# A change to a kernel

A Trainium2 kernel in raw Bass. Each change is traced through the code before it is run; then its result is given, and at the end why.

## The inputs

From the reference program:

~~~python
D_MODEL = 1024
BATCH = 1
SEQ = 256
DEPTH = 1
M_HEADS = 4
M_HEAD_DIM = 128
M_WIDTH = M_HEADS * M_HEAD_DIM
M_CONV = 4
M_CHUNK = 64
A_HEADS = 8
A_HEAD_DIM = 64
A_WIDTH = A_HEADS * A_HEAD_DIM
MOBA_BLOCK = 256
MOBA_TOPK = 3
Q_BLOCK = 64
ROPE_THETA = 10000.0
D_FF = ((8 * D_MODEL + 3 * 256 - 1) // (3 * 256)) * 256
N_MOD = 6
IN_SPLITS = (M_WIDTH, M_WIDTH, M_WIDTH, M_WIDTH, M_HEADS, M_HEADS, A_WIDTH, A_WIDTH, A_WIDTH, D_MODEL, D_MODEL)
D_IN = 4 * M_WIDTH + 2 * M_HEADS + 3 * A_WIDTH + 2 * D_MODEL
F_GATE_OFFSET = 4 * M_WIDTH + M_HEADS
RMS_EPS = 1e-6
POOL_WINDOWS = (2, 4, 8, 16)
N_POOL_GROUPS = len(POOL_WINDOWS)
POOL_GROUP_DIM = D_MODEL // 8
POOL_WIDTH = N_POOL_GROUPS * POOL_GROUP_DIM
SSD_WIDTH = D_MODEL
SSD_HEAD_DIM = 64
SSD_HEADS = SSD_WIDTH // SSD_HEAD_DIM
SSD_GROUPS = 2
HEADS_PER_GROUP = SSD_HEADS // SSD_GROUPS
SSD_STATE = 128
SSD_CONV = 4
SSD_CHUNK = 128
CONV_DIM = SSD_WIDTH + 2 * SSD_GROUPS * SSD_STATE
PEER_HEADS = 8
D_KEY = 256
def setup_inputs(seed=0):
    out = dict(first_inputs(seed))
    for name, value in second_inputs(seed + 1).items():
        if name != "x":
            out[name + "_2"] = value
    return out
def setup_inputs(seed=0):
    import zlib
    import numpy as np
    out = dict(_drawn_inputs(seed))
    spreads = {}
    factors = {'ada_b': 2.704,
     'norm1_g': 8.0,
     'norm2_g': 7.099,
     'conv_b': 64.0,
     'm_norm_g': 8.0,
     'norm_mix_2': 6.003,
     'norm_ffn_2': 22.064,
     'pool_b_2': 8.0,
     'pool_scale_2': 3.61,
     'conv_b_2': 21.836,
     'd_skip_2': 200.0,
     'ssd_norm_2': 36.118,
     'norm_final_2': 25.711}
    for name, (base, spread) in spreads.items():
        noise = np.random.default_rng([zlib.crc32(name.encode()), seed]).standard_normal(out[name].shape)
        drawn = base * np.exp(spread * noise) if base else spread * noise
        out[name] = jnp.asarray(drawn.astype(out[name].dtype))
    for name, factor in factors.items():
        out[name] = (out[name] * factor).astype(out[name].dtype)
    return out
~~~

## The kernel

This version passes the check below. Parts that the changes do not touch are left out, as marked.

~~~python
from contextlib import ExitStack, contextmanager
import concourse.bass as bass
from concourse import mybir
F32 = mybir.dt.float32
F32R = mybir.dt.float32r
I32 = mybir.dt.int32
U32 = mybir.dt.uint32
ALU = mybir.AluOpType
ACT = mybir.ActivationFunctionType
AX = mybir.AxisListType
P = 128
T = 256
NT = T // P
D = 1024
KC = D // P
MH, MD = 4, 128
# ... lines 17 to 27 left out
QH, NK, TOPK = 8, 128, 16
EPS = 1e-6
# ... lines 30 to 52 left out
RING_A = (("tok_v", 4), ("gates", 1), ("mixers", 40), ("ssq2", 1), ("gate", 22),
          ("ssq_both", 1), ("win2_z", 8), ("ssd_decay", 20), ("x_scale", 1), ("ssq_ssd", 1), ("ssq_ffn", 1), ("query", 16),
          ("experts", 128), ("ssq_final", 1))
RING_D = (("ssq1", 1), ("tok_qk", 4), ("qk", 8), ("gate_cols", 1), ("attn_scores", 8), ("m_decay", 4), ("m_scores", 4),
# ... lines 57 to 72 left out
A_AT, D_AT = starts(RING_A), starts(RING_D)
BESIDE_Z = {8: ("qkT", 0), 9: ("qkT", 2), 10: ("qkT", 4), 11: ("qkT", 6), 17: ("probsT", 0), 18: ("probsT", 2),
            19: ("probsT", 4), 20: ("probsT", 6), 21: ("attn", 0), 22: ("attn", 2)}
MIXER_BANKS = {}
# ... lines 77 to 93 left out
    before = {c: c.n for c in per}
# ... lines 95 to 101 left out
class Own:
    def __init__(self, eng, sem):
        self.eng, self.sem, self.count = eng, sem, Count()
    def __call__(self, ins):
        ins.then_inc(self.sem, 1)
        self.count.n += 1
        self.eng.wait_ge(self.sem, self.count.value())
class Fill:
    def __init__(self, pe, psum, ready, drained):
        self.pe, self.psum, self.ready, self.drained, self.count = pe, psum, ready, drained, Count()
    def bank(self):
        n = self.count.n
        self.count.n += 1
        assert n >= BANKS or self.count.loop is None
        if n >= BANKS:
            self.pe.wait_ge(self.drained, self.count.value(BANKS))
        return self.psum[:, n % BANKS, :]
    def full(self, ins):
        ins.then_inc(self.ready, 1)
class Empty:
    def __init__(self, eng, psum, ready, drained):
        self.eng, self.psum, self.ready, self.drained, self.count = eng, psum, ready, drained, Count()
    def bank(self):
        n = self.count.n
        self.count.n += 1
        self.eng.wait_ge(self.ready, self.count.value())
        return self.psum[:, n % BANKS, :]
    def free(self, ins, settle=False):
        ins.then_inc(self.drained, 1)
        if settle:
            self.eng.wait_ge(self.drained, self.count.value())
def two_mixers_program(nc, x, c, c_2, pos, cols_in, bias_tok, pool_w, keys, ada, ada2, gates, tok, feat, proj,
                       wout, gateup, down, dt, win2, wout2, query, expert_down, expert_up, out):
    with ExitStack() as ctx:
# ... lines 136 to 138 left out
        def sem(name):
            if name not in sems:
                sems[name] = ctx.enter_context(nc.semaphore(name))
            return sems[name]
        psA = ctx.enter_context(nc.psum_tensor("psA", [P, BANKS, 512], F32))
# ... lines 144 to 166 left out
        eps = sb("eps", [P, 1])
# ... lines 168 to 187 left out
        ADA_SLOTS = 4
# ... lines 189 to 196 left out
        c_banks = psA[:, 2:4, :].rearrange("p b n -> p (b n)")
# ... lines 198 to 201 left out
        xn = temp(KC, T)
# ... lines 203 to 209 left out
        nd = part(arena, ADA_SLOTS * D + 2 * D, NT * MH, MD + 1)
        TOKS_AT = ADA_SLOTS * D + 2 * D + 2048 + Z_N * T
# ... lines 212 to 214 left out
        yaT = part(arena, TOKS_AT, 4, T)
        ymT = part(arena, TOKS_AT + 1024, MH, T)
        PROBS_AT = TOKS_AT + 2048 + 1024 + NT * MH * (MD + 1) + 2048 + 2048 + 2048
        y_hi, y_lo = split_in("y", PROBS_AT - 2048, 8)
# ... lines 219 to 224 left out
        after = ADA_SLOTS * D + 2 * D
# ... lines 226 to 266 left out
        m_cols = part(small, 0, 2, MH, NT)
# ... lines 268 to 271 left out
        m_stat = part(small, 80, 5, NT * MH)
# ... lines 273 to 310 left out
        def sel(h, heads):
            return ident[0:heads, h:h + 1].broadcast_to([heads, P])
# ... lines 313 to 315 left out
        a_ready, a_drained = sem("a_ready"), sem("a_drained")
        d_ready, d_drained = sem("d_ready"), sem("d_drained")
        block = ctx.enter_context(nc.Block())
        @block.sync
        def _(sp):
# ... lines 321 to 324 left out
            sp.dma_start(c_row[:, 0, :], c.broadcast_to([P, D])).then_inc(sem("c_in"), 16)
            sp.dma_start(bias_rows[0:TOK_BLOCKS, 0:512], bias_tok[:, :]).then_inc(sem("bias_in"), 16)
            units, adas = Count(), Count()
# ... lines 328 to 337 left out
            def load_ada(src):
                n = adas.n
                adas.n += 1
                if n >= ADA_SLOTS:
                    sp.wait_ge(ada_used, adas.value(ADA_SLOTS))
                sp.dma_start(ada_ring[:, n % ADA_SLOTS, :], src).then_inc(ada_full[n % ADA_SLOTS], 16)
            def stream(src, n, beside=None):
                turns, rest = divmod(n, 4)
                with repeat(sp, turns, {units: 4, adas: 4} if beside else {units: 4}) as i:
                    for j in range(4):
                        load(src(i * 4 + j))
                        if beside:
                            load_ada(beside(i * 4 + j))
                for j in range(turns * 4, n):
                    load(src(j))
            tok_chunks = tok.rearrange("(b q) p n -> p b q n", b=TOK_BLOCKS)
            for kc in range(KC):
                load_ada(ada[kc])
                load_ada(ada[KC + kc])
                load(tok_chunks[:, 0:2, kc // 2, kc % 2 * 512:kc % 2 * 512 + 512], 512)
                if kc % 2 == 0:
# ... lines 359 to 366 stand in the diff
                    load_ada(ada[adas.n])
                if u == 12:
# ... lines 369 to 385 stand in the diff
                    if j % 2 == 1:
                        load_ada(ada2[i * 4 + j // 2])
                    if j % 4 == 3:
                        load_ada(ada2[i * 2 + (j // 4 + 20)])
            stream(lambda u: down[u], 8, lambda u: ada[u + 40])
            stream(lambda u: down[u + 8], 8, lambda u: ada2[u + 30])
            for j in range(6):
                load(down[16 + j])
                if j < 2:
                    load_ada(ada2[38 + j])
            load(dt[0])
            stream(lambda u: win2[u], 24)
            sp.wait_ge(d_drained, D_AT["down"] + 4)
# ... lines 399 to 401 left out
            for u in range(16):
                load(query[u])
                if u % 2 == 1:
                    load_ada(ada2[u // 2 + 40])
# ... lines 406 to 412 left out
        def _(pool):
# ... lines 414 to 425 left out
            def lower_weights(n_units):
                for _ in range(2 * n_units):
# ... lines 428 to 450 left out
        def _(act):
            A = Empty(act, psA, a_ready, a_drained)
# ... lines 453 to 458 left out
            nc.scalar.copy(bias_hi[rows, :], bias_rows[rows, 0:512]).then_inc(sem("bias_hi"), 1)
# ... lines 460 to 463 left out
            def split_half():
# ... lines 465 to 471 left out
                nc.scalar.copy(w_hi[:, n % SLOTS * HALF:(n % SLOTS + 1) * HALF],
                               raw[:, n % 8 * HALF:(n % 8 + 1) * HALF]).then_inc(hi_ready, 1)
            def split(n_units=1):
                for _ in range(2 * n_units):
                    split_half()
            def table_of_roots():
                nc.scalar.activation(one_root, eps[:, 0:1], ACT.Sqrt)
# ... lines 479 to 485 left out
            def roots_of(name):
                if name == "ssq_both":
# ... lines 488 to 491 left out
                    nc.scalar.activation(roots[:, 0, :], sums[:, 0, :], ACT.Sqrt,
                                         bias=eps[:, 0:1]).then_inc(sem("x_roots"), 1)
                    nc.scalar.activation(roots[:, 1, :], sums[:, 1, :], ACT.Sqrt,
                                         bias=eps_both).then_inc(sem("roots"), 1)
                else:
                    A.free(nc.scalar.activation(rms[:, :], A.bank()[:, 0:T], ACT.Sqrt, bias=eps[:, 0:1]))
            def norm_modulated(name, sq, shifts, ready=None):
# ... lines 499 to 501 left out
                for j in range(KC):
                    norm_modulated.n += 1
                    act.wait_ge(sem("xn_ready"), norm_modulated.n)
                    nc.scalar.activation(h_hi[:, j, :], sq[:, j, :], ACT.Identity, bias=shifts[:, j:j + 1],
# ... lines 506 to 508 left out
            for k in range(KC // 2):
                act.wait_ge(sem(f"x_in{k // 2}"), 16)
                nc.scalar.activation(xn[:, 2 * k:2 * k + 2, :], xT[:, 2 * k:2 * k + 2, :], ACT.Square,
# ... lines 512 to 514 left out
            def c_to_banks():
                for k in range(2):
                    nc.scalar.copy(c_banks[:, k * 512:(k + 1) * 512],
                                   c_row[:, 0, k * 512:(k + 1) * 512]).then_inc(sem("c_banks"), 1)
            c_to_banks()
            act.wait_ge(d_ready, D_AT["ssq1"] + 1)
            nc.scalar.activation(rms[:, :], psD[:, D_AT["ssq1"] % BANKS, 0:T], ACT.Sqrt,
                                 bias=eps[:, 0:1]).then_inc(d_drained, 1)
            act.wait_ge(sem("angles"), 1)
            nc.scalar.activation(trig[:, 0:2, :, :], trig[:, 0:2, :, :], ACT.Sin).then_inc(sem("trig"), 1)
            def first_h(j):
                act.wait_ge(ada_used, 2 * j + 2)
                nc.scalar.activation(scale_cols[:, 0, j:j + 1], mods[:, 0, KC + j:KC + j + 1], ACT.Identity,
                                     bias=scale_b[:, j:j + 1], scale=col("norm1", j))
                own(nc.scalar.activation(mods[:, 0, j:j + 1], mods[:, 0, j:j + 1], ACT.Identity,
                                         bias=col("ada_b", j), scale=1.0))
                act.wait_ge(sem("x_inverted"), j + 1)
                own(nc.scalar.activation(xn[:, j, :], xn[:, j, :], ACT.Identity, bias=mods[:, 0, j:j + 1],
                                         scale=scale_cols[:, 0, j:j + 1]))
                nc.scalar.copy(h_hi[:, j, :], xn[:, j, :]).then_inc(sem("h_hi"), 1)
# ... lines 535 to 541 left out
            def log1p_exp(k, between=None):
                n = MH if k == 0 else SH
# ... lines 544 to 550 left out
            for t in range(NT):
                A.free(nc.scalar.copy(v_tok[:, t, :], A.bank()))
            split(5)
            for t in range(NT):
                A.free(nc.scalar.copy(v_ext[:, t, :, 0:MD], A.bank().rearrange("p (h d) -> p h d", h=MH)))
            A.count.n += 1
            def qk_bias(j):
                split(1)
                at = D_AT["qk"] + j
                act.wait_ge(d_ready, at + 1)
                b = psD[:, at % BANKS, :]
                nc.scalar.activation(b[:, T:2 * T], b[:, 0:T], ACT.Identity,
                                     bias=col("b_feat", j)).then_inc(sem("qk_biased"), 1)
# ... lines 564 to 569 left out
            nc.scalar.activation(r_e[0:MH, :], r_t[0:MH, :], ACT.Exp, scale=-1.0).then_inc(sem("exp_m"), 1)
            qk_bias(7)
            def m_silu(first):
                for j in range(first, first + 4):
                    act.wait_ge(d_drained, D_AT["qk"] + j + 1)
                    nc.scalar.activation(convT[:, j, :], convT[:, j, :], ACT.Silu,
                                         bias=col("conv_b", j)).then_inc(sem("m_qk"), 1)
            def softmax_exp(first):
                act.wait_ge(sem("nmx"), first // 4 + 1)
                for h in range(first, first + 2):
                    for t in range(NT):
                        p = probs[:, h, 0:P] if t == 0 else probs[:, h, P:3 * P]
                        k = h * NT + t
                        nc.scalar.activation(p, p, ACT.Exp, bias=nmx[:, k:k + 1], scale=AD ** -0.5,
                                             accum_out=sums[:, k:k + 1]).then_inc(sem("exps"), 1)
            def m_decay_exp(first):
                for h in range(first, first + 2):
                    act.wait_ge(sem("m_args"), h + 1)
                    for t in range(NT):
                        a = mw[:, h, 0:T] if t == 0 else mw[:, h, T:3 * P]
                        nc.scalar.activation(a, a, ACT.Exp, bias=m_cols[:, 0, h, t:t + 1]).then_inc(sem("m_w"), 1)
            def z_sigmoid(a, b):
                act.wait_ge(a_drained, MIXER_BANKS["z", b - 1] + 1)
# ... lines 593 to 609 stand in the diff
                                            bias=col("b_feat", u)))
                if u in BESIDE_Z:
                    step, first = BESIDE_Z[u]
                    for j in range(first, first + 2):
                        b = A.bank()
                        if step == "qkT":
                            A.free(nc.scalar.copy(qkT[:, j % 2, j // 2, :], b[:, 0:T]))
# ... lines 617 to 633 stand in the diff
            def upper_m(j):
                act.wait_ge(sem("merged"), j + 1)
                nc.scalar.copy(h_hi[:, j, :], mT[:, j, :]).then_inc(sem("m_hi"), 1)
            for j in range(KC):
                split(1)
                if j >= 1:
# ... lines 640 to 643 left out
            for j in range(KC):
                if j < KC - 1:
                    split(1)
                square(xT[:, :, :], xn, j, 1, (d_drained, D_AT["wout"] + j + 1), "x_squared")
            split(1)
            norm_modulated("ssq2", xn, mods[:, 0, 3 * KC:4 * KC])
            def f_upper(j):
                act.wait_ge(d_drained, j + (D_AT["up"] + 1))
                nc.scalar.copy(f_hi[:, j, :], fT[:, j, :]).then_inc(sem("f_hi"), 1)
            def gate(j):
                split(2)
                A.free(nc.scalar.activation(fT[:, j, :], A.bank()[:, 0:T], ACT.Silu))
# ... lines 656 to 664 left out
            for at, n, src in ((0, T, mask_st[:, :]), (T, P, mask_st[:, 0:P])):
                nc.scalar.copy(mask_r[:, at:at + n], src).then_inc(sem("decay_consts"), 1)
            nc.scalar.copy(ident_r, ident[:, :]).then_inc(sem("decay_consts"), 1)
            for at in (0, P, 2 * P):
                nc.scalar.copy(u_rows[0:LOW_ROWS + SH, at:at + P],
# ... lines 670 to 675 left out
            squares(xT[:, :, :], xn2, lambda k: (d_drained, D_AT["down"] + k + 1))
# ... lines 677 to 683 left out
            def xbc_silu(j):
                act.wait_ge(d_drained, D_AT["xbc"] + j + 1)
                nc.scalar.activation(xbcT[:, j, :], xbcT[:, j, :], ACT.Silu,
                                     bias=col("conv_b2", j)).then_inc(sem("xbc"), 1)
# ... lines 688 to 691 left out
            for at, n in ((0, 0), (T, P)):
                nc.scalar.copy(u_rows[0:SH, at:at + T - n], r_u[0:SH, n:T]).then_inc(sem("u_upper"), 1)
# ... lines 694 to 697 left out
            for j in range(KC):
                if j < KC - 1:
                    split(1)
                A.free(nc.scalar.activation(z2T[:, Z2_Z + j, :], A.bank()[:, 0:T], ACT.Silu))
# ... lines 702 to 704 left out
            act.wait_ge(d_drained, D_AT["dt_cols"] + 1)
            for h in range(SH):
                if h % 2 == 0 and h // 2 < NPOOL:
                    A.free(nc.scalar.copy(z2T[:, Z2_POOL + h // 2, :], A.bank()[:, 0:T]))
                if h >= 4:
                    act.wait_ge(d_ready, D_AT["ssd"] + (h - 4) // 2 + 1)
                b = A.bank()
                nc.scalar.activation(ssd_w[:, h % 4, 0:T], b[:, 0:T], ACT.Exp, bias=s_cols[:, 0, 0, h:h + 1])
                A.free(nc.scalar.activation(ssd_w[:, h % 4, T:3 * P], b[:, T:3 * P], ACT.Exp,
                                            bias=s_cols[:, 0, 1, h:h + 1]))
                if h % 2 == 1 and h // 2 < NPOOL:
                    split(1)
            def upper_mix(j):
                nc.scalar.copy(mix_hi[:, j, :], mixT[:, j, :]).then_inc(sem("mix_hi"), 1)
            def upper_pool():
                for j in range(NPOOL):
                    act.wait_ge(d_drained, D_AT["pool"] + j + 1)
# ... lines 722 to 726 left out
            nc.scalar.activation(rms[:, :], A.bank()[:, 0:T], ACT.Sqrt, bias=eps[:, 0:1]).then_inc(sem("y_roots"), 1)
# ... lines 728 to 735 left out
            squares(xT[:, :, :], xn2, lambda k: (d_drained, D_AT["wout2"] + k + 1))
# ... lines 737 to 739 left out
            for j in range(2 * QH):
                split(1)
                b = A.bank()
                if j >= 4:
                    act.wait_ge(d_ready, D_AT["scores"] + j - 4 + 1)
                A.free(nc.scalar.copy(xn2[:, j % 4, :], b[:, 0:T]))
            act.wait_ge(d_drained, D_AT["scores"] + 2 * QH)
# ... lines 747 to 763 left out
            for j in range(P - LATE + EARLY, P, 2):
                nc.scalar.copy(arena[:, j * T:(j + 2) * T],
                               ones[:, :].unsqueeze(1).broadcast_to([P, 4, P])).then_inc(sem("last_ones"), 1)
# ... lines 767 to 773 left out
            def u_upper(j, slot):
                nc.scalar.copy(u_hi[:, slot, :], U[:, j, :]).then_inc(sem("u_hi"), 1)
# ... lines 776 to 780 left out
            act.wait_ge(a_drained, A_AT["experts"] + P)
# ... lines 782 to 788 left out
            for h in range(2):
                act.wait_ge(sem("y_banks"), 2 * h + 1)
                nc.scalar.copy(y_tok[:, 0, h * HALF:(h + 1) * HALF], psA[:, 2 * h, :]).then_inc(sem("y_first"), 1)
# ... lines 792 to 794 left out
        def _(dve):
            Dr = Empty(dve, psD, d_ready, d_drained)
# ... lines 797 to 799 left out
            V.memset(eps[:, :], EPS).then_inc(sem("eps_set"), 1)
# ... lines 801 to 804 left out
            def ada_block(which, j, c=None):
                n = ada_n.n
                ada_n.n += 1
                s = n % ADA_SLOTS
                at = 16 * (n // ADA_SLOTS + 1)
                dve.wait_ge(ada_full[s], at if ada_n.loop is None else ada_n.loop * 4 + at)
                V.scalar_tensor_tensor(out=ada_ring[:, s, :], in0=ada_ring[:, s, :], scalar=1.0,
                                       in1=c_row[:, which, :] if c is None else c, op0=ALU.mult, op1=ALU.mult,
                                       accum_out=mods[:, which, bass.ds(j, 1)]).then_inc(ada_used, 1)
# ... lines 814 to 834 left out
            def inverse_root(name):
                if name != "ssq_both":
                    dve.wait_ge(*((sem("y_roots"), 1) if name == "ssq_ssd" else (a_drained, A_AT[name] + 1)))
                    own(V.reciprocal(rinv[:, :], rms[:, :]))
# ... lines 839 to 847 left out
            def norm_modulated(name, xn_, gain, shift):
# ... lines 849 to 860 left out
                if name == "ssq_both":
                    dve.sem_inc(a_drained, 1)
# ... lines 863 to 890 left out
            for k in range(2):
                dve.wait_ge(sem("x_squares"), 2 * k + 2)
                own(V.tensor_tensor(xn[:, 4 * k:4 * k + 2, :], xn[:, 4 * k:4 * k + 2, :],
                                    xn[:, 4 * k + 2:4 * k + 4, :], ALU.add))
            own(V.tensor_tensor(xn[:, 0:2, :], xn[:, 0:2, :], xn[:, 4:6, :], ALU.add))
            V.tensor_tensor(xn[:, 0, :], xn[:, 0, :], xn[:, 1, :], ALU.add).then_inc(sem("x_sums"), 1)
            def inverted(j):
                V.tensor_tensor(xn[:, j, :], xT[:, j, :], rinv[:, :], ALU.mult).then_inc(sem("x_inverted"), 1)
            def first_h_lo(j):
                dve.wait_ge(sem("h_hi"), j + 1)
                lower(h_lo[:, j, :], xn[:, j, :], h_hi[:, j, :], "h_lo")
            dve.wait_ge(sem("c_banks"), 2)
            for j in range(KC):
                ada_block(0, j, c_banks)
                if j == 0:
                    dve.wait_ge(d_drained, D_AT["ssq1"] + 1)
                    own(V.reciprocal(rinv[:, :], rms[:, :]))
# ... lines 908 to 910 left out
                ada_block(0, KC + j, c_banks)
# ... lines 912 to 917 left out
            for b in range(2):
                for t in range(NT):
                    bank = Dr.bank()
                    turned = bank.rearrange("p (g d) -> p g d", d=32)
                    dst = toks[:, t, b * 512:(b + 1) * 512]
                    cos, sin = [trig[:, z, t, :].unsqueeze(1).broadcast_to([P, 16, 32]) for z in range(2)]
                    V.tensor_tensor(dst.rearrange("p (g d) -> p g d", d=32), turned, cos, ALU.mult)
                    own(V.tensor_tensor(turned, turned, sin, ALU.mult))
                    d, s = [v.rearrange("p (h z d) -> p z h d", z=2, d=32) for v in (dst, bank)]
# ... lines 927 to 932 stand in the diff
            own(V.tensor_scalar(r_f[0:MH, :], b[32:32 + MH, 0:T], col("b_f", parts=MH), None, ALU.add))
            dve.sem_inc(a_drained, 1)
            def log1p_exp(k, n, beside=None):
                V.scalar_tensor_tensor(out=r_abs[0:n, :], in0=r_f[0:n, :], scalar=-1.0, in1=r_f[0:n, :],
                                       op0=ALU.mult, op1=ALU.max).then_inc(sem("row_abs"), 1)
# ... lines 938 to 944 left out
                own(V.reciprocal(r_abs[0:n, :], r_u[0:n, :]))
# ... lines 946 to 948 left out
            def conv_pair(j, dst, weights, at, biased=None):
# ... lines 950 to 956 left out
                for back in range(CONV):
                    for k in range(2):
                        tap = cols[:, w + (j + k) * CONV + CONV - 1 - back:w + (j + k) * CONV + CONV - back]
                        if back == 0:
                            ins = V.tensor_scalar(dst[:, j + k, :], banks[k], tap, None, ALU.mult)
                        else:
                            dve.wait_ge(own.sem, own.count.value(1 if back < CONV - 1 else 1 - k))
                            ins = V.scalar_tensor_tensor(out=dst[:, j + k, back:T], in0=banks[k][:, 0:T - back],
                                                         scalar=tap, in1=dst[:, j + k, back:T],
                                                         op0=ALU.mult, op1=ALU.add)
                        if back < CONV - 1:
                            ins.then_inc(own.sem, 1)
                            own.count.n += 1
                        else:
                            Dr.free(ins)
            def conv_qk(j):
                conv_pair(j, convT, "conv_w", T, sem("qk_biased"))
            log1p_exp(0, MH, lambda: conv_qk(0))
            conv_qk(2)
            R = slice(0, MH)
# ... lines 977 to 986 left out
            Dr.free(V.tensor_copy(m_cols.rearrange("p k h t -> p k t h"),
                                  b[:, 0:16].rearrange("p (k t h) -> p k t h", k=2, t=NT)), settle=True)
            dve.sem_inc(sem("m_cols"), 1)
            for h in range(AH):
                b = Dr.bank()
                own(V.tensor_tensor_reduce(probs[:, h, 0:P], b[:, 0:P], mask_ts[:, P:T], 1.0, LOWEST,
                                           ALU.add, ALU.max, mx[:, 2 * h:2 * h + 1]))
# ... lines 994 to 1000 stand in the diff
            for h in range(MH):
                b = Dr.bank()
                V.tensor_tensor(mw[:, h, T:3 * P], b[:, P:T], mask_st[:, 0:P], ALU.add)
# ... lines 1004 to 1010 stand in the diff
                for t in range(NT):
                    p = probs[:, h, 0:P] if t == 0 else probs[:, h, P:3 * P]
                    k = h * NT + t
                    V.tensor_scalar(p, p, rsums[:, k:k + 1], None, ALU.mult).then_inc(sem("probs"), 1)
            for h in range(MH):
# ... lines 1016 to 1053 stand in the diff
            dve.wait_ge(sem("sig_ready"), 4)
            dve.wait_ge(sem("c_banks"), 4)
            for j in range(KC):
                Dr.free(V.tensor_tensor(mT[:, j, :], Dr.bank()[:, 0:T], zT[:, Z_GA + j, :], ALU.mult))
                Dr.free(V.tensor_tensor(xn[:, j, :], Dr.bank()[:, 0:T], zT[:, Z_GB + j, :], ALU.mult), settle=True)
# ... lines 1059 to 1066 stand in the diff
            def residual(j, bank, gate_col):
                return V.scalar_tensor_tensor(out=xT[:, j, :], in0=bank, scalar=gate_col[:, j:j + 1],
                                              in1=xT[:, j, :], op0=ALU.mult, op1=ALU.add)
            def residual_all(gate_col):
                for k in range(BANKS):
                    b = Dr.bank()
                    residual(2 * k, b[:, 0:T], gate_col)
                    Dr.free(residual(2 * k + 1, b[:, T:2 * T], gate_col), settle=True)
            def add_square(j):
                dve.wait_ge(sem("x_squared"), j + 1)
                V.tensor_tensor(xn[:, 0, :], xn[:, 0, :], xn[:, j, :], ALU.add).then_inc(sem("x_added"), 1)
                dve.wait_ge(sem("x_added"), j)
            for j in range(KC):
                if j == 6:
                    ada_bias(0, 3, 5, "ada_b", 40)
# ... lines 1082 to 1089 stand in the diff
                    lows.n = 2 * DVE_FIRST
                    dve.wait_ge(lo_ready, lows.n)
                    lower_weights()
            lower_weights()
            norm_modulated("ssq2", xn, scale_cols[:, 1, :], mods[:, 0, 3 * KC:4 * KC])
            both = both_w.rearrange("p k c -> p c k")
            own(V.memset(both[:, 0, :], 1.0))
            own(V.tensor_tensor(both[:, 1, :], col("normf", 0, KC), col("normf", 0, KC), ALU.mult))
            V.tensor_scalar(both[:, 1, :], both[:, 1, :], EPS, None, ALU.add).then_inc(sem("both_w"), 1)
# ... lines 1099 to 1101 left out
            def up_chunk(j, behind=True):
                b = Dr.bank()
                dve.wait_ge(a_drained, j + (A_AT["gate"] + 1))
                Dr.free(V.tensor_tensor(fT[:, j, :], b[:, 0:T], fT[:, j, :], ALU.mult))
# ... lines 1106 to 1108 left out
            for j in range(FC):
                lower_weights()
                if 2 <= j:
                    ada_block(1, j - 2)
                lower_weights()
                up_chunk(j, j > 0)
                if j >= 2 and j % 2 == 1:
                    ada_block(1, j // 2 + 19)
# ... lines 1117 to 1119 left out
            for j in range(20):
                if j < 18:
                    ada_block(*((0, j + 40) if j < 8 else (1, j + 22)))
# ... lines 1123 to 1134 left out
            Dr.free(V.tensor_scalar(r_f[S, :], Dr.bank()[S, 0:T], col("dt_bias", parts=SH), None, ALU.add),
                    settle=True)
# ... lines 1137 to 1155 left out
            own(V.reciprocal(inv_t[:, 0, :], inv_t[:, 1, :]))
            b = Dr.bank()
            V.tensor_scalar(s_cols[:, 0, :, :].rearrange("p t h -> p (t h)"), b[:, 0:2 * SH], -1.0, None, ALU.mult)
            Dr.free(V.tensor_copy(s_cols[:, 1, :, :].rearrange("p t h -> p (t h)"), b[:, 2 * SH:4 * SH]), settle=True)
            for j in range(4):
                t, side = divmod(j, 2)
                heads = slice(side * SH // 2, (side + 1) * SH // 2)
                Dr.free(V.tensor_tensor(
                    xs_tok[:, t, side * 512:(side + 1) * 512].rearrange("p (h d) -> p h d", d=SP),
                    Dr.bank().rearrange("p (h d) -> p h d", d=SP),
                    s_cols[:, 1, t, heads].unsqueeze(2).broadcast_to([P, SH // 2, SP]), ALU.mult))
            for g in range(SG):
                Dr.free(V.tensor_copy(cbT[:, g, :], Dr.bank()[:, 0:3 * P]), settle=True)
            def ssd_weights(j):
                g = j // (KC // SG)
                dve.wait_ge(a_drained, decay_bank(2 * j + 1) + 1)
                w = ssd_w[:, j % 2 * 2:j % 2 * 2 + 2, :]
                V.tensor_tensor(w, w, cbT[:, g, :].unsqueeze(1).broadcast_to([P, 2, 3 * P]),
                                ALU.mult).then_inc(sem("ssd_w"), 1)
            def ssd_out(j):
                Dr.free(V.scalar_tensor_tensor(out=mixT[:, NPOOL + j, :], in0=xbcT[:, j, :], scalar=col("d_skip", j),
                                               in1=Dr.bank()[:, 0:T], op0=ALU.mult, op1=ALU.add), settle=True)
# ... lines 1178 to 1180 left out
            def pool_sums(g):
                if g == 0:
                    dve.wait_ge(a_drained, pool_bank(NPOOL - 1) + 1)
# ... lines 1184 to 1224 left out
            dve.sem_inc(a_drained, 2)
            residual_all(mods[:, 1, 2 * KC:3 * KC])
            norm_modulated("ssq_ffn", xn2, scale_cols[:, 1, :], mods[:, 1, 3 * KC:4 * KC])
            for j in range(2 * QH):
                Dr.free(V.tensor_copy(scores[:, :, j, :], Dr.bank()[:, 0:NT * NK].rearrange("p (t n) -> p t n", t=NT)),
                        settle=j == 2 * QH - 1)
# ... lines 1231 to 1234 left out
            def step(fn):
                for t in range(NT):
                    dve.wait_ge(own.sem, own.count.value(1))
                    dve.sem_inc(sem("top_steps"), 1)
# ... lines 1239 to 1304 left out
            def multiply_late(j):
# ... lines 1306 to 1309 left out
                V.tensor_tensor(U[:, j, :], b[:, T:2 * T], U[:, j, :], ALU.mult).then_inc(a_drained, 1)
                dve.wait_ge(a_drained, late_n.value() + (A_AT["experts"] + P - LATE))
            one_hots(0)
            dve.wait_ge(a_drained, A_AT["experts"] + P - LATE)
# ... lines 1314 to 1353 left out
        def _(pe):
            A = Fill(pe, psA, a_ready, a_drained)
            Dr = Fill(pe, psD, d_ready, d_drained)
# ... lines 1357 to 1365 left out
            def begun(ins):
                if halves.n > 1:
                    ins.then_inc(half_used, 1)
# ... lines 1369 to 1462 left out
            def tok_bank(R, block):
                b = R.bank()
                rows = slice(0, TOK_BLOCKS)
                for part_ in (bias_hi, bias_lo):
                    mm(b, block_r[rows, block:block + 1].broadcast_to([TOK_BLOCKS, P]), part_[rows, :],
# ... lines 1468 to 1471 left out
            banks = [[tok_bank(A, 2) for _ in range(NT)]]
            banks = [[tok_bank(Dr, 0) for _ in range(NT)], [tok_bank(Dr, 1)]] + banks
            pe.wait_ge(sem("x_sums"), 1)
            Dr.full(mm(ssq_bank[:, 0:T], ones[:, :], xn[:, 0, :], start=True, stop=True))
# ... lines 1476 to 1488 left out
            banks.append([tok_bank(A, 3) for _ in range(NT)])
# ... lines 1490 to 1492 left out
            columns(Dr, 2 * MH, h_parts, ends=False)
            def gate_cols():
                pe.wait_ge(sem("exp_m"), 1)
                b = Dr.bank()
                for k, src in ((0, r_i), (1, r_e)):
                    for t in range(NT):
                        at = (k * NT + t) * MH
                        last = nc.tensor.transpose(b[:, at:at + MH], src[0:MH, t * P:(t + 1) * P],
                                                   ident[0:MH, 0:MH])
                Dr.full(last)
            def turn_qk(j):
                pe.wait_ge(d_drained, D_AT["tok_qk"] + 2 * NT)
# ... lines 1505 to 1510 left out
            def attn_scores(h):
                pe.wait_ge(a_drained, MIXER_BANKS["qkT", 2 * (h // 2) + 1] + 1)
# ... lines 1513 to 1517 left out
            def m_decay(h):
                pe.wait_ge(sem("neg_m"), 1)
                b = Dr.bank()
                Dr.full(mm(b[:, 0:T], sel(h, MH), r_f[0:MH, :], start=True, stop=True))
            def m_scores(h):
                pe.wait_ge(sem("m_qk"), 2 * MH)
                q, k = convT[:, h, :], convT[:, MH + h, :]
# ... lines 1525 to 1533 left out
            def attn_out(pr):
                b = A.bank()
                for z in range(2):
                    h = 2 * pr + z
                    pe.wait_ge(a_drained, MIXER_BANKS["probsT", h] + 1)
# ... lines 1539 to 1544 left out
            def m_out(h):
                pe.wait_ge(d_drained, D_AT["m_scores"] + h + 1)
                pe.wait_ge(a_drained, A_AT["tok_v"] + 2 * NT)
                b = Dr.bank()
                mm(b[:, 0:MD + 1], mw[:, h, 0:P], v_ext[:, 0, h, :], start=True, stop=True)
                mm(b[:, MD + 1:2 * (MD + 1)], mw[:, h, P:T], v_ext[:, 0, h, :], start=True, stop=False)
                Dr.full(mm(b[:, MD + 1:2 * (MD + 1)], mw[:, h, T:3 * P], v_ext[:, 1, h, :], start=False, stop=True))
            def turn_y(h):
                pe.wait_ge(sem("m_normed"), 1)
                b = Dr.bank()
                for t in range(NT):
                    last = nc.tensor.transpose(b[:, t * P:(t + 1) * P], nd[:, 2 * h + t, 0:MD], ident[:, :])
                Dr.full(last)
# ... lines 1558 to 1564 stand in the diff
                    gate_cols()
                if u in BESIDE_Z:
                    step, first = BESIDE_Z[u]
                    for j in range(2):
                        in_ring_a[step](first + j)
                if u in in_ring_d:
# ... lines 1571 to 1574 left out
            with repeat(pe, 2, {halves: 8, Dr.count: 8}):
                for _ in range(8):
                    b = Dr.bank()
                    y = [part_[:, _ % 2 * 4:_ % 2 * 4 + 4, :] for part_ in (y_hi, y_lo)]
                    ready = (lambda k: (sem("y_lo"), 4 + k + 1)) if _ == 0 else None
# ... lines 1580 to 1584 left out
            mm(b[:, 0:T], ones[:, :], xn[:, 0, :], start=True, stop=False)
            pe.wait_ge(sem("x_squared"), KC)
            A.full(mm(b[:, 0:T], ones[:, :], xn[:, KC - 1, :], start=False, stop=True))
# ... lines 1588 to 1624 left out
            def ssd_decay(h):
                b = A.bank()
                rows = slice(0, LOW_ROWS + SH)
                mm(b[:, 0:3 * P], picks_r[rows, h:h + 1].broadcast_to([LOW_ROWS + SH, P]), u_rows[rows, :],
# ... lines 1629 to 1669 left out
            def key_scores(j):
                pe.wait_ge(a_drained, A_AT["query"] + j + 1)
# ... lines 1672 to 1712 left out
            pe.wait_ge(a_drained, A_AT["experts"] + P)
# ... lines 1714 to 1816 left out
~~~

## The check

Each version is built for the chip and then run in the instruction-level simulator with its race detector on. The run must end, and the outputs must be finite and agree with the reference within bounds. A version can fail by a data race, a semaphore race, a deadlock, NaN or inf, wrong values, a read of memory that it has not written, or a refusal by the build. The simulator fills memory that was never written with NaN and refuses most reads of bytes that still belong to an earlier tile.

## Change 1, to the kernel above

~~~diff
--- before.py
+++ after.py
@@ -359,8 +359,10 @@
                     load(tok[8 + kc // 2])
             for q in range(4):
                 load(tok[12 + q])
+                if q >= 1:
+                    load_ada(ada[adas.n])
             load(gates[0])
-            ada_behind = {4: 1, 5: 1, 6: 1, 7: 1, 14: 1, 15: 1, 17: 1, 18: 1, 20: 1, 22: 1}
+            ada_behind = (4, 5, 6, 7, 11, 12, 16, 17, 18, 19, 20, 22, 24, 25, 26)
             for u in range(Z_N):
                 load(feat[u])
                 if u in ada_behind:
@@ -369,17 +371,14 @@
                     sp.dma_start(c_row[:, 1, :], c_2.broadcast_to([P, D])).then_inc(sem("c_in"), 16)
             for u in range(8):
                 load(proj[u])
-                if u >= 6:
+                if u >= 3:
                     load_ada(ada[adas.n])
             for u in range(8):
                 load(wout[u])
-                for _ in range(1 if u < 4 else 2 if u >= 5 else 0):
+                if u == 0:
                     load_ada(ada[adas.n])
             for u in range(4):
                 load(gateup[u])
-                if u == 0:
-                    load_ada(ada[adas.n])
-                    load_ada(ada[adas.n])
             for i in range(5):
                 for j in range(8):
                     load(gateup[i * 8 + (j + 4)])
@@ -593,17 +592,19 @@
                 nc.scalar.activation(zT[:, a:b, :], zT[:, a:b, :], ACT.Sigmoid).then_inc(sem("sig_ready"), 1)
             def m_root():
                 act.wait_ge(sem("m_ms"), 1)
-                nc.scalar.activation(m_stat[:, 3, :], m_stat[:, 2, :], ACT.Sqrt, bias=eps[:, 0:1],
+                nc.scalar.activation(m_stat[:, 3, :], m_stat[:, 2, :], ACT.Sqrt,
                                      scale=1.0 / MD).then_inc(sem("m_rms"), 1)
-            def upper_y(j):
-                nc.scalar.copy(y_hi[:, j, :], ymT[:, j, :] if j < MH else yaT[:, j - MH, :]).then_inc(sem("y_hi"), 1)
+            def upper_ym():
+                for j in range(MH):
+                    act.wait_ge(d_drained, D_AT["ymT"] + j + 1)
+                    nc.scalar.copy(y_hi[:, j, :], ymT[:, j, :]).then_inc(sem("y_hi"), 1)
             def last_silus():
                 m_silu(4)
                 silu_c(1)
             beside = {10: lambda: m_silu(0), 11: last_silus, 12: lambda: softmax_exp(0),
                       13: lambda: softmax_exp(2), 14: lambda: softmax_exp(4), 15: lambda: softmax_exp(6),
                       16: lambda: m_decay_exp(0), 17: lambda: m_decay_exp(2), 19: lambda: z_sigmoid(Z_MO, 14),
-                      20: lambda: z_sigmoid(14, 20), 23: m_root, 25: lambda: z_sigmoid(20, 25)}
+                      20: lambda: z_sigmoid(14, 20), 21: m_root, 25: lambda: z_sigmoid(20, 25), 26: upper_ym}
             for u in range(8, Z_N):
                 split_half()
                 A.free(nc.scalar.activation(zT[:, u, :], A.bank()[:, 0:T], ACT.Identity,
@@ -617,17 +618,11 @@
                         elif step == "probsT":
                             A.free(nc.scalar.copy(probsT[:, j, :], b[:, 0:3 * P]))
                         else:
+                            nc.scalar.copy(y_hi[:, MH + j, :], b[:, 0:T])
                             A.free(nc.scalar.copy(yaT[:, j, :], b[:, 0:T]))
                 if u in beside:
                     beside[u]()
-                if u == 24:
-                    act.wait_ge(a_drained, MIXER_BANKS["attn", 3] + 1)
-                    for j in range(4):
-                        upper_y(MH + j)
                 split_half()
-            for j in range(MH):
-                act.wait_ge(d_drained, D_AT["ymT"] + j + 1)
-                upper_y(j)
             z_sigmoid(25, Z_N)
             c_to_banks()
             next_stage()
@@ -927,6 +922,8 @@
                     own(V.tensor_tensor(d[:, 0, :, :], d[:, 0, :, :], s[:, 1, :, :], ALU.subtract))
                     Dr.free(V.tensor_tensor(d[:, 1, :, :], d[:, 1, :, :], s[:, 0, :, :], ALU.add), settle=True)
             own(V.memset(r_s[0:SH, :], 0.0))
+            for j in range(3):
+                ada_block(0, 2 * KC + j)
             dve.wait_ge(a_ready, A_AT["gates"] + 1)
             b = psA[:, A_AT["gates"] % BANKS, :]
             own(V.tensor_scalar(r_i[0:MH, :], b[0:MH, 0:T], col("b_i", parts=MH), None, ALU.add))
@@ -994,7 +991,7 @@
                 Dr.free(V.tensor_tensor_reduce(probs[:, h, P:3 * P], b[:, P:3 * P], mask_ts[:, :], 1.0, LOWEST,
                                                ALU.add, ALU.max, mx[:, 2 * h + 1:2 * h + 2]), settle=True)
                 if h % 2 == 1:
-                    ada_block(0, h // 2 + 16)
+                    ada_block(0, h // 2 + 19)
                 if h % 4 == 3:
                     V.tensor_scalar(nmx[:, 2 * h - 6:2 * h + 2], mx[:, 2 * h - 6:2 * h + 2], -(AD ** -0.5), None,
                                     ALU.mult).then_inc(sem("nmx"), 1)
@@ -1004,7 +1001,7 @@
                 Dr.free(V.tensor_tensor(mw[:, h, 0:T], b[:, 0:T], mask_st[:, :], ALU.add), settle=True)
                 dve.sem_inc(sem("m_args"), 1)
                 if h % 2 == 1:
-                    ada_block(0, h // 2 + 20)
+                    ada_block(0, h // 2 + 23)
             dve.wait_ge(sem("exps"), AH * NT)
             own(V.reciprocal(rsums, sums))
             for h in range(AH):
@@ -1016,38 +1013,49 @@
                 dve.wait_ge(sem("m_w"), 2 * h + 2)
                 Dr.free(V.scalar_tensor_tensor(out=mw[:, h, :], in0=Dr.bank()[:, 0:3 * P], scalar=MD ** -0.5,
                                                in1=mw[:, h, :], op0=ALU.mult, op1=ALU.mult))
+            for j in range(2):
+                ada_block(0, 25 + j)
             for h in range(MH):
-                Dr.free(V.tensor_copy(nd[:, 2 * h:2 * h + 2, :],
-                                      Dr.bank()[:, 0:2 * (MD + 1)].rearrange("p (t d) -> p t d", t=NT)), settle=True)
+                b = Dr.bank()[:, 0:2 * (MD + 1)].rearrange("p (t d) -> p t d", t=NT)
+                own(V.tensor_copy(nd[:, 2 * h:2 * h + 2, :], b))
+                for t in range(NT):
+                    ins = V.tensor_tensor_reduce(xn[:, 0, t * MD:(t + 1) * MD], b[:, t, 0:MD], nd[:, 2 * h + t, 0:MD],
+                                                 1.0, 0.0, ALU.mult, ALU.add, m_stat[:, 2, 2 * h + t:2 * h + t + 1])
+                    if t == 0:
+                        own(ins)
+                Dr.free(ins, settle=True)
+                if h == 1:
+                    for j in range(2):
+                        ada_block(0, 27 + j)
             den = nd[:, :, MD:MD + 1].rearrange("p a b -> p (a b)")
             own(V.scalar_tensor_tensor(out=m_stat[:, 0, :], in0=den, scalar=-1.0, in1=den,
                                        op0=ALU.mult, op1=ALU.max))
             own(V.tensor_tensor(m_stat[:, 0, :], m_stat[:, 0, :], m_cols[:, 1, :, :].rearrange("p h t -> p (h t)"),
                                 ALU.max))
-            own(V.reciprocal(m_stat[:, 1, :], m_stat[:, 0, :]))
-            own(V.tensor_tensor(nd[:, :, 0:MD], nd[:, :, 0:MD],
-                                m_stat[:, 1, :].unsqueeze(2).broadcast_to([P, NT * MH, MD]), ALU.mult))
-            for k in range(NT * MH):
-                own(V.tensor_tensor_reduce(xn[:, 0, 0:MD], nd[:, k, 0:MD], nd[:, k, 0:MD], 1.0, 0.0,
-                                           ALU.mult, ALU.add, m_stat[:, 2, k:k + 1]))
-            dve.sem_inc(sem("m_ms"), 1)
+            own(V.scalar_tensor_tensor(out=m_stat[:, 1, :], in0=m_stat[:, 0, :], scalar=EPS * MD, in1=m_stat[:, 0, :],
+                                       op0=ALU.mult, op1=ALU.mult))
+            V.scalar_tensor_tensor(out=m_stat[:, 2, :], in0=m_stat[:, 1, :], scalar=1e-36, in1=m_stat[:, 2, :],
+                                   op0=ALU.max, op1=ALU.add).then_inc(sem("m_ms"), 1)
+            ada_block(0, 29)
             dve.wait_ge(sem("m_rms"), 1)
             own(V.reciprocal(m_stat[:, 4, :], m_stat[:, 3, :]))
             V.tensor_tensor(nd[:, :, 0:MD], nd[:, :, 0:MD],
                             m_stat[:, 4, :].unsqueeze(2).broadcast_to([P, NT * MH, MD]),
                             ALU.mult).then_inc(sem("m_normed"), 1)
-            def lower_y(n, j):
-                dve.wait_ge(sem("y_hi"), n + 1)
+            def lower_y(j):
                 lower(y_lo[:, j, :], ymT[:, j, :] if j < MH else yaT[:, j - MH, :], y_hi[:, j, :], "y_lo")
             for j in range(MH):
-                lower_y(j, MH + j)
+                dve.wait_ge(a_drained, MIXER_BANKS["attn", j] + 1)
+                lower_y(MH + j)
+            ada_block(0, 30)
             dve.wait_ge(sem("sig_ready"), 1)
             for h in range(MH):
                 Dr.free(V.scalar_tensor_tensor(out=ymT[:, h, :], in0=Dr.bank()[:, 0:T], scalar=col("m_norm", h),
                                                in1=zT[:, Z_MO + h, :], op0=ALU.mult, op1=ALU.mult))
             dve.wait_ge(d_drained, D_AT["ymT"] + MH)
             for j in range(MH):
-                lower_y(MH + j, j)
+                dve.wait_ge(sem("y_hi"), j + 1)
+                lower_y(j)
             def lower_m(j):
                 dve.wait_ge(sem("m_hi"), j + 1)
                 lower(h_lo[:, j, :], mT[:, j, :], h_hi[:, j, :], "m_lo")
@@ -1059,8 +1067,8 @@
                 V.tensor_tensor(mT[:, j, :], mT[:, j, :], xn[:, j, :], ALU.add).then_inc(sem("merged"), 1)
                 if j >= 2:
                     lower_m(j - 2)
-                if 1 <= j < 7:
-                    ada_block(0, j + 21, c_banks)
+                if 1 <= j < 4:
+                    ada_block(0, j + 30, c_banks)
             lower_m(KC - 2)
             lower_m(KC - 1)
             ada_bias(0, 2, 3, "ada_b", 24)
@@ -1082,8 +1090,7 @@
                     gains(0, 1, 4, "norm2")
                 Dr.free(residual(j, Dr.bank()[:, 0:T], mods[:, 0, 2 * KC:3 * KC]), settle=True)
                 if j < 6:
-                    ada_block(0, 2 * j + 28, c_banks)
-                    ada_block(0, 2 * j + 29, c_banks)
+                    ada_block(0, j + 34, c_banks)
                 if j >= 2:
                     add_square(j - 1)
                 if j == KC - 2:
@@ -1558,7 +1565,7 @@
             in_ring_a = {"qkT": turn_qk, "probsT": turn_probs, "attn": attn_out}
             in_ring_d = {9: (attn_scores, 0), 10: (attn_scores, 2), 11: (attn_scores, 4), 12: (attn_scores, 6),
                          13: (m_decay, 0), 14: (m_decay, 2), 16: (m_scores, 0), 17: (m_scores, 2),
-                         19: (m_out, 0), 20: (m_out, 2), 25: (turn_y, 0), 26: (turn_y, 2)}
+                         19: (m_out, 0), 20: (m_out, 2), 23: (turn_y, 0), 24: (turn_y, 2)}
             for u in range(8, Z_N):
                 unit(A, h_parts)
                 if u == 8:
~~~

### Trace

1. Hunks in order.
- SP: three `load_ada` behind tok q=1..3; `ada_behind` has 15 entries; proj loads one for u>=3; wout one at u==0; gateup none. Touches the 4-slot `ada_ring`, `ada_used`, `ada_full`.
- ACT: `m_root` loses its eps bias and moves to u=21; `upper_y` becomes `upper_ym` at u=26; the attention `y_hi` copy moves beside the `yaT` copy.
- DVE: blocks 16..18 after the rotation; renumbered blocks 19..24; new blocks 25..30; norm statistics taken per head from PSUM; `lower_y` waits on `a_drained` for attention heads; merged loop runs blocks 31..33; wout loop runs 34..39.
- PE: `turn_y` moves to u=23 and 24.

2. Do the ada loads and uses agree in number and order? The first loop loads 16 (n=0..15). Tok q=1..3 gives n=16,17,18. The 15 entries give n=19..33. Proj u=3..7 gives n=34..38. Wout u=0 gives n=39. DVE uses 0..15, then `2 * KC + j` = 16..18, `h // 2 + 19` = 19..22, `h // 2 + 23` = 23,24, then 25,26, 27,28, 29, 30, `j + 30` = 31..33 for j=1..3, and `j + 34` = 34..39. Both sides are 40 long and in the same order, so each slot holds the block DVE expects.

3. Attention halves of y: can DVE read `y_hi[:, MH + j, :]` before it is written? ACT issues `nc.scalar.copy(y_hi[:, MH + j, :], b[:, 0:T])` without an increment and then `A.free(nc.scalar.copy(yaT[:, j, :], b[:, 0:T]))`. DVE waits `a_drained` at `MIXER_BANKS["attn", j] + 1`. The Trainium skill describes the ScalarE queue as strict FIFO, so the increment of the second copy comes behind the first. For j<MH, `upper_ym` increments `y_hi` 1..4 and DVE waits `j + 1`. The counts match.

4. Per-head statistics. `own(V.tensor_copy(nd...))` completes before the reduce reads `nd`. For t=0 the reduce is passed to `own`; for t=1 it goes to `Dr.free(ins, settle=True)`, which waits. in0 is PSUM and in1 is SBUF, so only one tensor input is in PSUM. The scratch is `xn[:, 0, 0:256]`, inside T. `m_stat[:, 1, :]` becomes EPS*MD*den², and the sum plus it, scaled by 1/MD, is mean square plus EPS*den²; its root is the old two-step divisor. The formula holds, with 1e-36 as a floor. Whether another reader of `xn` is live depends on omitted lines; the old code also wrote `xn[:, 0, 0:MD]` here.

5. When is each slot freed? `load_ada` increments `adas.n` and then does `sp.wait_ge(ada_used, adas.value(ADA_SLOTS))`, so load n waits for `ada_used` >= n-3, meaning block n-4 is finished. The first trips: n=16,17,18 wait for 13,14,15, all from the first DVE loop. n=19 (u=4) waits for 16; n=20,21,22 (u=5,6,7) wait for 17,18,19, blocks 16..18, which need only the tok_qk banks, whose loads precede.

6. Middle trips. n=23 at u=11 needs block 19, after attention scores h=1, issued by PE at u=9. n=24 at u=12 needs block 20, h=3, PE u=10. n=25 and 26 at u=16,17 need blocks 21 and 22 (PE u=11,12). n=27,28 at u=18,19 need 23 and 24 (m_decay, PE u=13,14). n=29 at u=20 needs block 25, after m_scores (PE u=16,17). n=30 at u=22 needs 26. n=31,32 at u=24,25 need 27 and 28, after m_out h=1 (PE u=19). n=33 at u=26 needs 29, after `m_ms`. Each depends on units at or before the one just loaded; how far ACT's splits run ahead is in omitted lines.

7. ACT at u=21 waits for `m_ms`, which DVE reaches after blocks 25..28. Block 28 is loaded at u=19, and m_out finishes at PE u=20. Block 29 (u=20) precedes `m_normed`, which PE needs at u=23. Block 30 (u=22) precedes ymT, which ACT needs at u=26. No cycle appears in these.

8. Last trips, proj. SP does `load(proj[u])` and, for u>=3, `load_ada(ada[adas.n])`.
- u=3, n=34: `ada_used` >= 31, block 30, before the merged loop.
- u=4, n=35: >= 32, block 31, merged j=1.
- u=5, n=36: >= 33, block 32, merged j=2.
- u=6, n=37: >= 34, block 33, merged j=3.
- u=7, n=38: >= 35, block 34.
Where is block 34 executed? The merged loop stops with `if 1 <= j < 4`, so its last is 33. Block 34 is `ada_block(0, j + 34, c_banks)` at j=0 of the next DVE loop, and it stands behind `Dr.free(residual(j, Dr.bank()[:, 0:T], mods[:, 0, 2 * KC:3 * KC]), settle=True)`.

9. Can that residual run? `Dr.bank()` there waits `d_ready` for the first wout bank (the counts use `D_AT["wout"] + j + 1`), the product with wout weights. `load(wout[0])` comes after the proj loop on the same SP stream. SP is held at `wait_ge(ada_used, 35)` inside proj u=7, so wout[0] is never issued. PE cannot fill the wout bank, DVE cannot pass the residual, `ada_used` stays at 34. The cycle is SP, PE, DVE, SP. Could another increment lift the count? Only `ada_block` is printed as incrementing `ada_used`, and the 40 uses match the 40 loads, so no spare block exists.

10. The same count on the old order as a control: n=26,27 at proj 6,7 waited for blocks 22,23 (merged j=1,2); wout 0..3 for 24..27; wout 5 for 28,29 (residual 0, wout[0] already loaded). The gateup pair waited for 34,35, residual 3. That order was free of the cycle. In the new one, n=39 at wout u=0 would also need block 35, behind residual 1 and wout[1], a second cycle of the same kind.

11. Ranking: data ordering of the new y and norm code closes on the printed waits. The proj u=7 wait is unsatisfiable on every schedule, since it rests on program order of SP and DVE. The forecast is a hang in the proj/wout region.

Verdict before the run: it deadlocks (chance of passing: 4 in 100).

### Result

The version deadlocked.

~~~text
DeadlockException: Deadlock detected!
simulate(): machine quiescent with 13 timeline(s) still parked — deadlock:
  Core 0: ACT waits for SP, SP waits for DVE, DVE waits for ACT.
  The program has branches, so an instruction said to be still to come may never run.
  Core 0: ACT is stuck at I-1602 (TensorCopy, kernel.py:471): raw_full1 (Sem101) is 208 and must be >= 224. SP I-260 (DMACopy, kernel.py:337) would add 16, but comes 1 instruction after I-258, where SP is stuck; 24 more instructions would add to it.
  Core 0: SP is stuck at I-258 (DMACopy, kernel.py:343): ada_used (Sem111) is 34 and must be >= 35. DVE I-3550 (TensorScalarPtr, kernel.py:806) would add 1, but comes 7 instructions after I-3538
~~~

## Trying a fix

Steps 8 to 10 found it: SP's `ada_used` 34, wanted 35, is load n=38 at proj u=7. ACT's `raw_full1`, 208 against 224, is likely `wout[0]`. Loads 38 and 39 must follow wout units; u=3 and u=4 leave slack.

~~~diff
--- before.py
+++ after.py
@@ -372,9 +372,9 @@
             for u in range(8):
                 load(proj[u])
-                if u >= 3:
+                if 3 <= u < 7:
                     load_ada(ada[adas.n])
             for u in range(8):
                 load(wout[u])
-                if u == 0:
+                if u in (3, 4):
                     load_ada(ada[adas.n])
             for u in range(4):
~~~

Load 38 now waits for block 34, behind residual 0, with `wout[0]` to `wout[3]` issued; load 39 waits for block 35, behind residual 1, with `wout[4]` issued. DVE uses them at residuals 4 and 5. The count stays 40, so the `ada2` loads keep their slots. Earlier waits were passed in the run. What remains is a hidden fault later on, or wrong values from the new norm code. Chance of passing: 85 in 100.

The patched version passed the check.

The run confirms that the hang is gone and the outputs agree; the patched version was not run on a chip. The patch cures the fault: loads 38 and 39 come behind the weights that their waits depend on, and no wait is added. It gives up only the two earlier positions in the SP stream, at proj u=7 and wout u=0. "likely `wout[0]`" in the cause was a guess at left-out lines. The two moves were not tested separately.

## Why change 1 failed

A load that waits for a consumer block must stand behind every weight load that this block depends on, since SP issues in program order. Before the change, the first loads whose blocks lay behind a residual were n=32 and 33 at wout u=5, with `wout[0]` long issued. The code's waits and program order decide this; unsatisfiable semaphore waits hang a chip too, as the Trainium skill's hang guide says (not run).

The trace in hindsight. Steps 8 and 9 decided it, with the SP wait and the place of block 34 behind `wout[0]`. Step 9's "The cycle is SP, PE, DVE, SP" differs from what stopped: the message gives ACT waits for SP, SP for DVE, DVE for ACT. DVE was parked on ACT, likely on `m_hi` in `lower_m`, before it came to the residual; the message as printed does not name that semaphore. The PE leg holds as a further block behind the same SP wait.

The second cycle of step 10, n=39 at wout u=0 needing block 35 behind `wout[1]`, recounts correctly; the patched version has that load at u=4. Step 6 left ACT's splits to omitted lines, and step 4 left other `xn` readers open; the patched version keeps both parts as the change wrote them, and the check objects to neither.

To carry over. When ring loads are moved on a DMA stream that also carries weights, compute for each the consumer block its wait needs, and check that this block depends on no weight loaded later on that stream, including through engines that split weights ahead of other work.
